# A change to a kernel

A Trainium2 kernel in raw Bass. Each change is traced through the code before it is run; then its result is given, and at the end why.

## The inputs

From the reference program:

~~~python
D_MODEL = 1024
BATCH = 1
SEQ = 256
DEPTH = 2
DEC_BATCH = 8
DEC_SEQ = 8
PAST_LEN = 2048
PAGE_SIZE = 128
MIX_WIDTH = D_MODEL
SGU_HEADS = 4
SGU_WIDTH = MIX_WIDTH // 2
SGU_HEAD_DIM = SGU_WIDTH // SGU_HEADS
CHUNK = 128
POOL_WINDOWS = (2, 4, 8, 16)
POOL_GROUPS = len(POOL_WINDOWS)
POOL_WIDTH = MIX_WIDTH - SGU_WIDTH
POOL_GROUP_DIM = POOL_WIDTH // POOL_GROUPS
POOL_BUF = max(POOL_WINDOWS) - 1
IN_WIDTH = 2 * SGU_WIDTH + POOL_WIDTH
D_FF = 7 * D_MODEL // 2
N_EXPERTS = 8
TOP_K = 2
N_DENSE = (DEPTH + 1) // 2
N_MOE = DEPTH // 2
EPS = 1e-6
kernel_name = 'hybrid_sgu_pool_adaln_decoder_step'
_drawn_inputs = setup_inputs
def setup_inputs(seed: int = 0) -> dict:
    key = jax.random.key(seed)
    ks = jax.random.split(key, 32)
    f32 = jnp.float32
    nrm = lambda k, shape, s: jax.random.normal(k, shape, f32) * s
    gain = lambda k, shape: 1.0 + nrm(k, shape, 0.02)
    return {
        'x_prompt': nrm(ks[0], (BATCH, SEQ, D_MODEL), 1.0),
        'x_sample': nrm(ks[1], (DEC_BATCH, DEC_SEQ, D_MODEL), 1.0),
        'state_pool': nrm(ks[2], (DEPTH, DEC_BATCH, POOL_BUF, POOL_WIDTH), 1.0),
        'c_prompt': nrm(ks[3], (BATCH, D_MODEL), 1.0),
        'c_sample': nrm(ks[4], (DEC_BATCH, D_MODEL), 1.0),
        'norm1_g': gain(ks[5], (DEPTH, D_MODEL)),
        'norm2_g': gain(ks[6], (DEPTH, D_MODEL)),
        'ada_w': nrm(ks[7], (DEPTH, D_MODEL, 6 * D_MODEL), 0.5 * D_MODEL ** -0.5),
        'ada_b': nrm(ks[8], (DEPTH, 6 * D_MODEL), 0.02),
        'w_in': nrm(ks[9], (DEPTH, D_MODEL, IN_WIDTH), D_MODEL ** -0.5),
        'v_norm_g': gain(ks[10], (DEPTH, SGU_WIDTH)),
        'v_norm_b': nrm(ks[11], (DEPTH, SGU_WIDTH), 0.02),
        'sgu_w': nrm(ks[12], (DEPTH, SGU_HEADS, CHUNK, CHUNK), CHUNK ** -0.5),
        'sgu_b': 1.0 + nrm(ks[13], (DEPTH, SGU_HEADS, CHUNK), 0.1),
        'pool_w': nrm(ks[14], (DEPTH, POOL_GROUPS, POOL_GROUP_DIM, POOL_GROUP_DIM), POOL_GROUP_DIM ** -0.5),
        'pool_scale': 1.0 + nrm(ks[15], (DEPTH, POOL_WIDTH), 0.1),
        'branch_a_g': gain(ks[16], (DEPTH, SGU_WIDTH)),
        'branch_b_g': gain(ks[17], (DEPTH, POOL_WIDTH)),
        'w_out': nrm(ks[18], (DEPTH, MIX_WIDTH, D_MODEL), MIX_WIDTH ** -0.5),
        'ffn_w1': nrm(ks[19], (N_DENSE, D_MODEL, D_FF), D_MODEL ** -0.5),
        'ffn_w3': nrm(ks[20], (N_DENSE, D_MODEL, D_FF), D_MODEL ** -0.5),
        'ffn_w2': nrm(ks[21], (N_DENSE, D_FF, D_MODEL), D_FF ** -0.5),
        'router_w': nrm(ks[22], (N_MOE, D_MODEL, N_EXPERTS), D_MODEL ** -0.5),
        'moe_w1': nrm(ks[23], (N_MOE, N_EXPERTS, D_MODEL, D_FF), D_MODEL ** -0.5),
        'moe_w3': nrm(ks[24], (N_MOE, N_EXPERTS, D_MODEL, D_FF), D_MODEL ** -0.5),
        'moe_w2': nrm(ks[25], (N_MOE, N_EXPERTS, D_FF, D_MODEL), D_FF ** -0.5),
        'final_g': gain(ks[26], (D_MODEL,)),
    }
def setup_inputs(seed=0):
    import zlib
    import numpy as np
    out = dict(_drawn_inputs(seed))
    spreads = {}
    factors = {'norm2_g': 3.449,
     'v_norm_g': 2.907,
     'v_norm_b': 2.82,
     'branch_a_g': 6.145,
     'branch_b_g': 6.316,
     'final_g': 2.777}
    for name, (base, spread) in spreads.items():
        noise = np.random.default_rng([zlib.crc32(name.encode()), seed]).standard_normal(out[name].shape)
        drawn = base * np.exp(spread * noise) if base else spread * noise
        out[name] = __import__('jax').numpy.asarray(drawn.astype(out[name].dtype))
    for name, factor in factors.items():
        out[name] = (out[name] * factor).astype(out[name].dtype)
    return out
~~~

## The kernel

This version passes the check below. Parts that the changes do not touch are left out, as marked.

~~~python
from contextlib import ExitStack
import numpy as np
import concourse.bass as bass
import concourse.mybir as mybir
F32 = mybir.dt.float32
F32R = mybir.dt.float32r
I32 = mybir.dt.int32
U32 = mybir.dt.uint32
ALU = mybir.AluOpType
ACT = mybir.ActivationFunctionType
AX = mybir.AxisListType
P = 128
D = 1024
# ... lines 14 to 18 left out
NS_TOK = NSEQ * TS
T = NP_TOK + NS_TOK
VBLK = (0, P, T - P)
BLK = [P, P, NS_TOK]
NBLK = len(BLK)
ROWS = 1 + NSEQ
NMOD = 6 * KD
QROWS = 32
# ... lines 27 to 29 left out
HALF = 512
BUF = 15
WIN = (2, 4, 8, 16)
PADP = 16
DFF = 3584
B = 512
KB = B // P
NSTEP = DFF // B
E = 8
EPS = 1e-6
NV = 84
# ... lines 41 to 48 stand in the diff
GROUP_COLS = 4 * B
GROUPS = [(0, 0, 4), (0, 0, 4), (0, 1, 8), (0, 2, 4), (0, 2, 4), (1, 0, 8), (1, 1, 8), (1, 2, 8)]
GROUP_AT = [sum(n for _, _, n in GROUPS[:g]) for g in range(len(GROUPS) + 1)]
FIRST_A, FIRST_B = 0, 1
SELF_A, SELF_B = [2, 6], [3, 7]
# ... lines 54 to 63 left out
XS_BANK, XS_BANK0, LOGIT_BANK, RANK_BANK, IDX_BANK = (6, 7), (3, 7), 3, 7, 5
ROW_BANK = [6, 7, 7, 7, 4, 7, 4, 7]
TURN_BANK = [5, 7, 5, 1, 4, 5, 5, 5]
KIND = []
START, START_S = {}, {}
n_plain = n_split = 0
for part in PARTS:
# ... lines 71 to 82 left out
U_MOE, S_MOE = len(KIND), n_split
# ... lines 84 to 86 left out
U_FFN = U_OF_SPLIT[S_FFN + 4] - 4
def build_program(nc):
# ... lines 89 to 104 left out
    d['item_rows'] = nc.dram_tensor("item_rows", (NI * P, D), F32, kind="Internal").ap()
# ... lines 106 to 108 left out
def write_program(nc, ctx, d, o):
    def sb(name, shape, dt=F32):
        return ctx.enter_context(nc.sbuf_tensor(name, shape, dt))
    def sem(name):
        return ctx.enter_context(nc.semaphore(name))
# ... lines 114 to 116 left out
    rank, cnt = rk[:, 0:NBLK, :], rk[:, NBLK, :]
    raw = sb("raw", [P, RAW, KB, B])
    w_hi = sb("w_hi", [P, SPL, KB, B], F32R)
    w_lo = sb("w_lo", [P, SPL, KB, B], F32R)
    def views(name, dt, *phases):
        size = max(sum(int(np.prod(sh)) for sh in ph) for ph in phases)
        area = sb(name, [P, size], dt)
        out = []
        for ph in phases:
            at, got = 0, []
            for sh in ph:
                n = int(np.prod(sh))
                v = area[:, at:at + n]
                if len(sh) == 2:
                    v = v.rearrange("p (a b) -> p a b", b=sh[1])
                elif len(sh) == 3:
                    v = v.rearrange("p (a b c) -> p a b c", b=sh[1], c=sh[2])
                got.append(v)
                at += n
            out.append(got)
        return out
# ... lines 138 to 155 left out
    ident = sb("ident", [P, P])
    ones = sb("ones", [P, P])
    below = sb("below", [P, P])
    iota = sb("iota", [P, P])
# ... lines 160 to 165 left out
    first = sb("first", [P, H, PADP])
# ... lines 167 to 182 left out
    eoff = sb("eoff", [P, E])
# ... lines 184 to 198 left out
    ext = run0[:, PAD:]
    ext2 = sb("ext2", [P, E])
    ebase = sb("ebase", [P, E])
    run1 = sb("run1", [P, PAD + E])
    upto = sb("upto", [P, NBLK + 1, E])
    run2 = sb("run2", [P, PAD + E])
# ... lines 205 to 213 stand in the diff
        [(H, T), (NBLK, HALF), (NBLK, HALF), (H, PADP + NP_TOK), (H, PADP + NP_TOK),
         (H, NSEQ, BUF + TS), (H, NSEQ, BUF + TS)],
        [(KD, T), (D,), (H * T + NBLK * D - KD * T - D,), (KB, T)],
        [(NBLK, D), (D,), (B,), (B,), (D,), (D,),
# ... lines 218 to 225 stand in the diff
    fgain = pp[:].rearrange("p a b -> p (a b)")[:, 0:D]
    gt2p = sp_[:].rearrange("p l a b c -> p (l a b c)")[:, 0:D]
    slot_oh = hrow[:, 0:2 * NBLK * P].rearrange("p (q s) -> p q s", s=P)
    oh0 = hrow[:, 2 * NBLK * P:3 * NBLK * P].rearrange("p (b s) -> p b s", s=P)
    xs_scaled = hf[:, :, NP_TOK:T]
    mrow = gt2s[:, 0:3 * P].rearrange("p (j c) -> p j c", c=P)
    scale_s, shift_s = e_y[0:NS_TOK], pp[:].rearrange("p a b -> p (a b)")[0:NS_TOK, 0:D]
    mod_cols = [gain[:, 1, 1].rearrange("p k r -> p (k r)"),
# ... lines 234 to 239 stand in the diff
    vrow = pst[0:NV, 0:DEPTH * P].rearrange("p (a b) -> p a b", b=P)
    NEWROWS = NS_TOK + BUF
    sps = hrow[:, 0:H * NEWROWS].rearrange("p (h t) -> p h t", t=NEWROWS)
    iota_i = rstd[:, 0:P].bitcast(I32)
    ps = ctx.enter_context(nc.psum_tensor("ps", [P, 8, 512], F32))
    raw_in = [sem(f"raw_in{i}") for i in range(RAW)]
    hi_ready = sem("hi_ready")
    lo_ready = sem("lo_ready")
    split_used = sem("split_used")
# ... lines 249 to 324 left out
    s_mm = sem("s_mm")
# ... lines 326 to 331 stand in the diff
    idx_ready = sem("idx_ready")
# ... lines 333 to 340 left out
    gath = sem("gath")
    xs_tr = sem("xs_tr")
    xlo = sem("xlo")
    xhi = sem("xhi")
    e_si = sem("e_si")
    e_mu = sem("e_mu")
    e_tr = sem("e_tr")
    e_hi = sem("e_hi")
    e_lo = sem("e_lo")
    zero_out = sem("zero_out")
    y_cp = sem("y_cp")
    y_out = sem("y_out")
    y_free = sem("y_free")
# ... lines 354 to 378 left out
    def step_units(w1, w3, w2, s):
        up = [wblock(w1, 0, s), wblock(w1, 1, s), wblock(w3, 0, s), wblock(w3, 1, s)] if s < NSTEP else []
        return up + ([wblock(w2, s - 1, 0), wblock(w2, s - 1, 1)] if s else [])
    def dyn_units(w1, w3, w2, s):
        def blk(w, r):
            return w[r * B:(r + 1) * B, bass.ts(s, B)].rearrange("(k p) n -> p k n", p=P)
        down = w2[bass.ts(s - 1, B), :]
# ... lines 386 to 388 left out
    def _(sp):
# ... lines 390 to 394 left out
        def load_ada(g, i0, i1):
            l, part, _ = GROUPS[g]
# ... lines 397 to 454 left out
        with sp.Fori(1, NSTEP) as s:
            for j, src in enumerate(dyn_units(*w, s)):
                sp.wait_ge(lo_ready, s * 6 + (S_FFN + 4 - 6 + j - RAW + 1))
                slot = (U_FFN + 4 + j) % RAW
# ... lines 459 to 462 left out
        def load_item(i, e, j0=0, j1=N_FFN):
            w = (d['moe_w1'][0, e], d['moe_w3'][0, e], d['moe_w2'][0, e])
            def put(j, src, s=None):
                n = i * N_FFN + (S_MOE + j - RAW + 1)
                sp.wait_ge(lo_ready, n if s is None else n + s * 6)
                slot = (U_MOE + j) % RAW
                sp.dma_start(raw[:, slot], src).then_inc(raw_in[slot], 16)
            for j, src in enumerate(step_units(*w, 0)):
                if j0 <= j < j1:
                    put(j, src)
            if j1 < N_FFN:
                return
            with sp.Fori(1, NSTEP) as s:
                for j, src in enumerate(dyn_units(*w, s)):
                    put(4 - 6 + j, src, s)
            for j, src in enumerate(step_units(*w, NSTEP)):
                put(4 + 6 * (NSTEP - 1) + j, src)
        sp.wait_ge(plain_used, n_plain)
        load_item(0, 0, 0, 3)
        sp.wait_ge(rows_cp, 2)
        sp.dma_start(d['mod_rows'].rearrange("j q c -> q j c"), mrow[0:KD * ROWS]).then_inc(rows_out, 16)
        sp.wait_ge(pool_mm, H * DEPTH)
        sp.wait_ge(d_done, DEPTH)
        sp.wait_ge(rows_out, 16)
        for j, (wide, narrow) in enumerate(((scale_row, scale_s), (shift_row, shift_s), (gt2p, gt2s[0:NS_TOK]))):
            by_row = d['mod_rows'][j].rearrange("(k r) c -> r k c", r=ROWS)
            sp.dma_start(wide.rearrange("p (k c) -> p k c", c=P), by_row[0].partition_broadcast(P)).then_inc(rows_in, 16)
            for b in range(NSEQ):
# ... lines 491 to 498 stand in the diff
            with sp.Fori(E, n_items) as i:
                ex = sp.value_load(table[0:1, bass.ds(i - E, 1)], min_val=0, max_val=E - 1)
                load_item(i, ex)
            sp.nop()
        for b in range(NBLK):
            n = BLK[b]
            sp.wait_ge(y_done, b + 1)
            dst = o[0][0, b * P:(b + 1) * P, :] if b < 2 else o[1].rearrange("b t d -> (b t) d")
            sp.dma_start(dst, y1[b][0:n]).then_inc(y_stored, 16)
        sp.wait_ge(y_stored, 16 * NBLK)
# ... lines 509 to 511 left out
    def _(gp):
        steps = [0]
        def step(ins):
            steps[0] += 1
            ins.then_inc(pool_step, 1)
            gp.wait_ge(pool_step, steps[0])
# ... lines 518 to 526 left out
        step(g.affine_select(out=ident[:], in_=ident[:], compare_op=ALU.not_equal, fill=1.0, base=0,
                             pattern=[[-1, P]], channel_multiplier=1))
# ... lines 529 to 557 left out
        for l in range(DEPTH):
# ... lines 559 to 585 left out
            if l + 1 < DEPTH:
# ... lines 587 to 589 left out
                gp.wait_ge(f_silu, 1)
                gp.wait_ge(v_stored, 32 * (l + 1))
# ... lines 592 to 597 stand in the diff
                            x[:, k:k + 2, NP_TOK:T].rearrange("p k (b t) -> p k b t", t=TS),
# ... lines 599 to 613 stand in the diff
            n = BLK[b]
# ... lines 615 to 620 stand in the diff
        gp.wait_ge(slot_nos, 1)
        for q in range(2 * NBLK):
            ins = g.tensor_scalar(slot_oh[:, q, :], iota[:], slot_no[:, q:q + 1], None, ALU.is_equal)
        ins.then_inc(slot_ready, 1)
        gp.wait_ge(counted, 1)
        n_items = gp.value_load(table[0:1, EXTRA_MAX:EXTRA_MAX + 1], min_val=E, max_val=NI)
        gp.wait_ge(tok_out, 16 * NBLK)
# ... lines 628 to 640 stand in the diff
        gp.wait_ge(routed, 1)
        last_item = gp.value_load(table[0:1, EXTRA_MAX + 1:], min_val=E - 1, max_val=NI - 1)
        gp.wait_ge(y_cp, last_item + 1)
        gp.dma_start(d['item_rows'][bass.ts(last_item - 1, P), :], e_y).then_inc(y_out, 16)
        def fetch_outputs(b, j, y, arrived):
            n = BLK[b]
            gp.indirect_dma_start(y[b][0:n], None, d['item_rows'],
                                  bass.IndirectOffsetOnAxis(ap=posi[0:n, j, b:b + 1], axis=0)).then_inc(arrived[b], 16)
        gp.wait_ge(y_out, last_item * 16)
        g.nop().then_inc(y_free, 1)
        gp.wait_ge(pos_int, 1)
        fetch_outputs(0, 0, y0, y_early)
        gp.wait_ge(slot_last, 1)
        gp.dma_start(d['slot_rows'], last_slot[:]).then_inc(slots_out, 16)
        gp.wait_ge(slots_out, 16)
        gp.dma_start(slot_row, d['slot_rows'].rearrange("p b -> (p b)").partition_broadcast(P)).then_inc(slots_in, 16)
        for b in range(1, NBLK):
            gp.wait_ge(lo_ready, n_items * N_FFN + (S_MOE - 46 + 12 * b))
            g.nop().then_inc(steps_done, 1)
            gp.wait_ge(steps_done, b)
            fetch_outputs(b, 0, y0, y_early)
        gp.wait_ge(lo_ready, n_items * N_FFN + (S_MOE - 4))
# ... lines 663 to 667 left out
    def _(act):
# ... lines 669 to 676 left out
        def hi_loop(u0, s0, j, t, per):
            act.wait_ge(raw_in[(u0 + j) % RAW], t * 16 + 16 * ((u0 + j) // RAW + 1))
            act.wait_ge(split_used, per + (s0 + j - SPL + 1))
            a.activation(w_hi[:, (s0 + j) % SPL], raw[:, (u0 + j) % RAW], ACT.Copy).then_inc(hi_ready, 1)
# ... lines 681 to 787 left out
        def project_in_next():
# ... lines 789 to 795 left out
                yb_copy(1, gi)
# ... lines 797 to 803 stand in the diff
            pool_norm(1)
        def mixer(l):
            act.wait_ge(split_used, S_IN[l] + N_IN)
# ... lines 807 to 844 left out
        def ffn_hi(used, mul, out=g_hi):
# ... lines 846 to 899 left out
        for half in range(2):
            cols = slice(half * HALF, (half + 1) * HALF)
# ... lines 902 to 906 left out
        for b in range(NBLK):
# ... lines 908 to 911 left out
            a.activation(x_tok[0:n, b, HALF:D], ps[0:n, 4 + b, :], ACT.Copy).then_inc(xtok_cp, 1)
        act.wait_ge(top_done, 1)
        a.activation(etop[:], dtop[:], ACT.Exp).then_inc(exp_done, 1)
        a.activation(v_std[:, 0:1], eps[:], ACT.Silu).then_inc(y_cp, 1)
        def xs_split_hi(n, banks=XS_BANK):
            for half in range(2):
                act.wait_ge(xs_tr, n + half)
# ... lines 919 to 925 stand in the diff
                hi_loop(U_MOE, S_MOE, j, turn, k)
            def e_silu_step(s):
                act.wait_ge(split_used, i * N_FFN + (S_MOE + 2) if s is None else i * N_FFN + s * 6 + (S_MOE - 2 + 2))
                act.wait_ge(e_mu, i * NSTEP + 1 if s is None else i * NSTEP + s + 1)
                a.activation(e_silu[:], ps[:, 0, :], ACT.Silu).then_inc(e_si, 1)
            def gt_split(n, out):
                act.wait_ge(e_tr, n)
                a.activation(out, ps[:, 2, :].rearrange("p (a b) -> p a b", b=P), ACT.Copy).then_inc(e_hi, 1)
# ... lines 934 to 945 left out
            act.wait_ge(split_used, i * N_FFN + (S_MOE + N_FFN - 4))
            if last:
                gt_split(i * NSTEP + NSTEP, gt2_hi)
                e_up(N_FFN - 1)
                for c in range(2):
# ... lines 951 to 970 stand in the diff
        a.activation(v_std[:, 0:1], eps[:], ACT.Sqrt)
# ... lines 972 to 992 left out
    def _(ve):
# ... lines 994 to 996 left out
        def step(ins):
            steps[0] += 1
            ins.then_inc(dve, 1)
            ve.wait_ge(dve, steps[0])
# ... lines 1001 to 1005 left out
        def lo_loop(u0, s0, j, per):
            ve.wait_ge(hi_ready, per + (s0 + j + 1))
            v.tensor_tensor(w_lo[:, (s0 + j) % SPL], raw[:, (u0 + j) % RAW], w_hi[:, (s0 + j) % SPL].bitcast(F32),
                            ALU.subtract).then_inc(lo_ready, 1)
# ... lines 1010 to 1343 left out
        for k in range(KB, KD, 2):
            if k == KB:
                ve.wait_ge(half_down, 1)
            else:
                ve.wait_ge(split_used, s1 + 38)
# ... lines 1349 to 1353 left out
        v.memset(e_g[:], 0.0).then_inc(e_mu, 1)
        for b in range(NBLK):
# ... lines 1356 to 1364 stand in the diff
        def row_shift(half, b):
            n, cols = BLK[b], slice(half * HALF, (half + 1) * HALF)
            ve.wait_ge(xg_scaled, half * NBLK + b + 1)
            v.tensor_tensor(htok[0:n, b, cols], htok[0:n, b, cols], (shift_row if b < 2 else shift_s)[0:n, cols],
# ... lines 1369 to 1402 left out
        step(v.scalar_tensor_tensor(out=own0[:], in0=rank[:, :, 0], scalar=1.0, in1=chosen[:, :, 0],
                                    op0=ALU.add, op1=ALU.mult))
# ... lines 1405 to 1412 left out
        def xs_split_lo(n, banks=XS_BANK):
            for half in range(2):
                part_k = slice(half * KB, (half + 1) * KB)
                ve.wait_ge(xhi, n + half)
                v.tensor_tensor(xs_lo[:, part_k, :], ps[:, banks[half], :].rearrange("p (b c) -> p b c", c=P),
                                xs_hi[:, part_k, :].bitcast(F32), ALU.subtract).then_inc(xlo, 1)
        xs_split_lo(1, XS_BANK0)
# ... lines 1420 to 1427 stand in the diff
            places = pos[:].rearrange("p j b -> p (j b)")
            step(v.tensor_reduce(places, tmpe[:], AX.X, ALU.add))
            step(v.tensor_tensor(at_least[:], places.unsqueeze(2).to_broadcast([P, 2 * NBLK, NI + 3]),
                                 thr[:].unsqueeze(1).to_broadcast([P, 2 * NBLK, NI + 3]), ALU.is_ge))
# ... lines 1432 to 1435 left out
            v.tensor_tensor(item_id[:], item_id[:], tokid[:].rearrange("p j b -> p (j b)").unsqueeze(2).to_broadcast(
                [P, 2 * NBLK, NI + 2]), ALU.mult).then_inc(slot_nos, 1)
# ... lines 1438 to 1444 left out
        def extra_items():
            item = iota[:, 0:EXTRA_MAX].unsqueeze(2).to_broadcast([P, EXTRA_MAX, E])
# ... lines 1447 to 1453 left out
        def sort_places():
# ... lines 1455 to 1463 left out
            v.tensor_tensor(y_gate[:], part[:, :, 0], part[:, :, 1], ALU.add).then_inc(pos_int, 1)
        def early_part(q):
            b, n = q // 2, BLK[q // 2]
            if q % 2 == 0:
                ve.wait_ge(y_early[b], 16)
                ve.wait_ge(xtok_cp, NBLK)
                step(v.scalar_tensor_tensor(out=y0[b][0:n], in0=y0[b][0:n], scalar=y_gate[0:n, 0, b:b + 1],
# ... lines 1471 to 1476 stand in the diff
            def e_mul(s):
                if s is None:
                    ve.wait_ge(split_used, i * N_FFN + (S_MOE + 4))
                    ve.wait_ge(e_si, i * NSTEP + 1)
                else:
                    ve.wait_ge(split_used, i * N_FFN + s * 6 + (S_MOE - 2 + 4))
                    ve.wait_ge(e_si, i * NSTEP + s + 1)
                v.tensor_tensor(e_g[:], e_silu[:], ps[:, 1, :], ALU.mult).then_inc(e_mu, 1)
# ... lines 1485 to 1516 left out
            else:
                with ve.Fori(1, NSTEP - 1) as s:
                    e_step(s)
# ... lines 1520 to 1535 stand in the diff
        ve.wait_ge(routed, 1)
        e_item(ve.value_load(table[0:1, EXTRA_MAX + 1:], min_val=E - 1, max_val=NI - 1), True)
        ve.wait_ge(slots_in, 16)
        v.tensor_scalar(slot_sel[:, 0:NBLK * P].rearrange("p (b t) -> p b t", t=P),
                        slot_row.rearrange("p (t b) -> p b t", b=NBLK), pidx[:, 0:1], None, ALU.is_equal).then_inc(sel_ready, 1)
        early_part(5)
        for c in range(2):
            cols = slice(c * B, (c + 1) * B)
            ve.wait_ge(last_hi, c + 1)
            v.tensor_tensor(ey_lo[:, cols], ps[:, 3 + c, :], ey_hi[:, cols].bitcast(F32), ALU.subtract).then_inc(last_lo, 1)
        def y_total(b):
            n = BLK[b]
            row = (gt2p if b < 2 else gt2s)[0:n]
            for c in range(2):
                cols = slice(c * B, (c + 1) * B)
# ... lines 1551 to 1569 left out
    def _(pe):
        t_ = nc.tensor
# ... lines 1572 to 1584 left out
        def ada(g, i0, i1):
            n_units = GROUPS[g][2]
            for i in range(i0, i1):
                if i == 0 and g > FIRST_B:
                    pe.wait_ge(row_out, GATE2 if g == NEXT else g)
                u = U_OF_PLAIN[GROUP_AT[g] + i]
                pe.wait_ge(raw_in[u % RAW], 16 * (u // RAW + 1))
                if g <= FIRST_B:
                    pe.wait_ge(half_in[u % RAW], 16 * (u // RAW + 1))
                for j in range(4):
                    k = 2 * i + j // 2 if n_units == 4 else i
                    ins = t_.matmul(ps[QROWS * j:QROWS * (j + 1), ROW_BANK[g], :], cT[:, k, :], raw[:, u % RAW, j, :],
                                    start=(i == 0), stop=(i == n_units - 1))
                ins.then_inc(plain_used, 1)
# ... lines 1599 to 1694 left out
        def p_pass(r, wt, ht, first_, last_, ready=None):
# ... lines 1696 to 1778 left out
        def by_parts(s, turn):
# ... lines 1780 to 1793 left out
                                        start=False, stop=(q == 2 and k == KB - 1))
            ins.then_inc(split_used, 1)
# ... lines 1796 to 1802 stand in the diff
                    ada(SELF_B[1], 2 * j - 6, 2 * j - 4)
                if j == 2:
                    pe.wait_ge(mod_add, SELF_A[1] + 1)
# ... lines 1806 to 1942 left out
        def up(wh, wl, r, bank0, fresh=False, turn=None):
            for k in range(KB):
                kk = r * KB + k
                if turn is not None and k == 2:
                    ada(turn, 6, 8)
                if turn is not None and k == 3:
                    ada_tr(turn)
                if fresh:
                    pe.wait_ge(h_ready, 8 + kk // 2 + 1)
                for m in range(4):
                    mc = slice(m * P, (m + 1) * P)
                    out = ps[:, bank0 + m, 0:T]
                    t_.matmul(out, wh[:, k, mc], h_hi[:, kk, 0:T], start=(kk == 0), stop=False)
                    t_.matmul(out, wh[:, k, mc], h_lo[:, kk, 0:T], start=False, stop=False)
                    ins = t_.matmul(out, wl[:, k, mc], h_hi[:, kk, 0:T], start=False, stop=(kk == KD - 1))
            ins.then_inc(split_used, 1)
        def down(wh, wl, bank0, gh=g_hi, gl=g_lo):
            for k in range(KB):
                for m in range(4):
                    mc = slice(m * P, (m + 1) * P)
                    out = ps[:, bank0 + m, 0:T]
                    t_.matmul(out, wh[:, k, mc], gh[:, k, :], start=(k == 0), stop=False)
                    t_.matmul(out, wh[:, k, mc], gl[:, k, :], start=False, stop=False)
                    ins = t_.matmul(out, wl[:, k, mc], gh[:, k, :], start=False, stop=(k == KB - 1))
            ins.then_inc(split_used, 1)
# ... lines 1968 to 2012 left out
        ins.then_inc(split_used, 1)
        pe.wait_ge(x_new, KD - 1)
        sum_ranges(8, 0, KD - 2)
        ada(SELF_A[1], 0, 1)
# ... lines 2017 to 2023 stand in the diff
        pe.wait_ge(x_new, KD + 3)
# ... lines 2025 to 2043 left out
        last = slice(0, NS_TOK)
# ... lines 2045 to 2051 left out
        for half in range(2):
# ... lines 2053 to 2060 left out
        def xs_transpose():
            for half in range(2):
                for k in range(KB):
                    at = half * HALF + k * P
                    ins = t_.transpose(ps[:, XS_BANK[half], k * P:(k + 1) * P], xs_tok[:, at:at + P], ident[:])
                ins.then_inc(xs_tr, 1)
        def item_tokens():
            pe.wait_ge(slot_ready, 1)
            for q in range(2 * NBLK):
                n = BLK[q % NBLK]
# ... lines 2071 to 2076 stand in the diff
                pe.wait_ge(lo_ready, k + (S_MOE + j + 1))
                return w_hi[:, (S_MOE + j) % SPL], w_lo[:, (S_MOE + j) % SPL]
            def e_up(w, r, bank):
                for k in range(KB):
                    kk = r * KB + k
                    ins = mm3(ps[:, bank, :], xs_hi[:, kk, :], xs_lo[:, kk, :], w[0][:, k, :], w[1][:, k, :],
                              kk == 0, kk == KD - 1)
                ins.then_inc(split_used, 1)
# ... lines 2085 to 2127 left out
            pe.wait_ge(e_lo, i * NSTEP + NSTEP)
            for c in range(2):
                e_down(e_unit(40 + c), c, False, True, gt2_hi, gt2_lo)
# ... lines 2131 to 2137 stand in the diff
        for b in range(NBLK):
            n = BLK[b]
            pe.wait_ge(y_in[b], 16)
            for c in range(2):
                cols, sel = slice(c * B, (c + 1) * B), slot_sel[:, b * P:b * P + n]
# ... lines 2143 to 2156 left out
~~~

## The check

Each version is built for the chip and then run in the instruction-level simulator with its race detector on. The run must end, and the outputs must be finite and agree with the reference within bounds. A version can fail by a data race, a semaphore race, a deadlock, NaN or inf, wrong values, a read of memory that it has not written, or a refusal by the build. The simulator fills memory that was never written with NaN and refuses most reads of bytes that still belong to an earlier tile. The race detector takes semaphore waits and drains, with what follows from them, as order. Queue order serves between TensorE's matmuls and transposes, except in the row-tile case below; on another engine it does not order a compute instruction's write after an earlier compute instruction's read, whatever the distance. It also counts as data races, when nothing orders them, two engines on one PSUM bank and 32-partition quadrant, reads included; two matmuls from different row tiles of one tiling mode into one bank and quadrant; and two Pool instructions in which different Q7 cores both read or both write the same 16 partitions, the cores being counted from each operand's start partition. A wait on an engine's compute instruction covers its earlier compute instructions. Most reads of SBUF or PSUM bytes last written under another tensor's name are refused, padding included.

## Change 1, to the kernel above

~~~diff
--- before.py
+++ after.py
@@ -41,8 +41,10 @@
 R_N1, R_N2, R_ADAB, R_PS, R_AG, R_BG, R_FG = 0, 8, 16, 64, 68, 72, 76
 RAW = 6
 SPL = 3
-EXTRA_MAX = 4
+EXTRA_MAX = 5
 NI = E + EXTRA_MAX
+N_NARROW = 4
+GROUPS_OF = [4] + [3, 3, 3, 3] + [4] * (E - 1 - N_NARROW)
 AHEAD = 2
 PAD = 4
 N_IN, N_OUT, N_FFN = 6, 4, 6 * NSTEP
@@ -205,9 +207,9 @@
     last_at = sb("last_at", [P, 1])
     last_slot = sb("last_slot", [P, NBLK])
     ((x_sq, xtok, _, buf_raw), (gw_raw, _, gs_raw), (uT, v_gelu, v_norm, wa, wb, wsa, wsb), (facc, zero_rows, _, silu_t),
-     (htok, xs_tok, e_silu, e_g, e_y, gt2s, oh, chosen, over1, posn, tmpe, own, later_by,
+     (htok, xs_tok, e_silu, e_g, e_y, gt2s, oh, chosen, over1, posn, tmpe, own, e_over,
       thr, tokid, at_least, item_id, item_no, slot_no,
-      idx_f, posi_f, dsum, y_ss, y_sd, y_rs, later, sooner, place, part, y_gate)) = views(
+      idx_f, posi_f, dsum, y_ss, y_sd, y_rs, later, sooner, place, part, y_gate, e_pairs, e_key, e_at, e_cap, mains_f)) = views(
         "plain", F32,
         [(H * T,), (NBLK, D), (2 * DEPTH * H * P,), (DEPTH, HALF)],
         [(DEPTH * H, P), (H * T + NBLK * HALF - DEPTH * H * P,), (DEPTH * H, P)],
@@ -218,8 +220,9 @@
          (2, NBLK, E), (NBLK, E), (NBLK, E), (NBLK, E), (2 * NBLK, E), (E,), (E,),
          (NI + 3,), (2, NBLK), (2 * NBLK, NI + 3), (2 * NBLK, NI + 2), (2 * NBLK,), (2 * NBLK,),
          (NI + 2,), (2, NBLK), (NBLK,), (NBLK,), (NBLK,), (NBLK,),
-         (NBLK,), (NBLK,), (2, NBLK), (2, 2, NBLK), (2, NBLK)])
+         (NBLK,), (NBLK,), (2, NBLK), (2, 2, NBLK), (2, NBLK), (E, E), (E,), (E,), (E,), (E,)])
     idx, posi = idx_f.bitcast(U32), posi_f.bitcast(U32)
+    mains = mains_f.bitcast(I32)
     g_f = silu_t
     hrow = hf[:].rearrange("p a b -> p (a b)")
     crow, cs_row = hrow[0:ROWS, 0:D], hrow[0:ROWS, D:2 * D]
@@ -234,6 +237,8 @@
                 mod[:, 1, 3 * KD:4 * KD].rearrange("p k r -> p (k r)"),
                 mod[:, 1, 5 * KD:6 * KD].rearrange("p k r -> p (k r)")]
     xrow = x[:].rearrange("p a b -> p (a b)")
+    xs_n = xrow[:, D:2 * D].rearrange("p (k c) -> p k c", c=P)
+    gt_n, gt2_n = (v.rearrange("p (k c) -> p k c", c=P) for v in (xrow[:, 2 * D:2 * D + 3 * P], hrow[:, 2 * D:2 * D + 3 * P]))
     y0 = [htok[:, b, :] for b in range(NBLK)]
     y1 = [hrow[:, 0:D], hrow[:, D:2 * D], xrow[:, 0:D]]
     diag = hrow[:, 2 * D:2 * D + NBLK * P].rearrange("p (b t) -> p b t", t=P)
@@ -326,6 +331,8 @@
     xg_done = sem("xg_done")
     s_cp = sem("s_cp")
     counted = sem("counted")
+    mains_ready = sem("mains_ready")
+    y_out_n = sem("y_out_n")
     fg_in = sem("fg_in")
     slot_ready = sem("slot_ready")
     idx_mm = sem("idx_mm")
@@ -491,8 +498,9 @@
                 sp.dma_start(narrow[b * TS:(b + 1) * TS].rearrange("p (k c) -> p k c", c=P),
                              by_row[1 + b].partition_broadcast(TS)).then_inc(rows_in, 16)
         load_item(0, 0, 3)
-        with sp.Fori(1, E) as e:
-            load_item(e, e)
+        sp.wait_ge(mains_ready, 1)
+        with sp.Fori(1, E) as i:
+            load_item(i, sp.value_load(mains[0:1, bass.ds(i, 1)], min_val=0, max_val=E - 1))
         sp.wait_ge(routed, 1)
         n_items = sp.value_load(table[0:1, EXTRA_MAX:EXTRA_MAX + 1], min_val=E, max_val=E + EXTRA_MAX)
         with sp.If(n_items > E):
@@ -592,6 +600,9 @@
                 step(g.memset(zero_rows, 0.0))
                 for e in range(E - 1, NI):
                     gp.dma_start(d['item_rows'][e * P:(e + 1) * P, :], zero_rows).then_inc(zero_out, 16)
+                for e in range(1, 1 + N_NARROW):
+                    n = GROUPS_OF[e] * QROWS
+                    gp.dma_start(d['item_rows'][e * P + n:(e + 1) * P, :], zero_rows[n:P]).then_inc(zero_out, 16)
         for k in range(0, KD, 2):
             gp.wait_ge(x_new, 2 * KD // 2 + k // 2 + 1)
             g.tensor_tensor(xs_scaled[:, k:k + 2, :].rearrange("p k (b t) -> p k b t", t=TS),
@@ -599,15 +610,36 @@
                             gain[:, 1, 1, k:k + 2, 1:ROWS].unsqueeze(3).to_broadcast([P, 2, NSEQ, TS]),
                             ALU.mult).then_inc(xs_scale, 1)
         gp.wait_ge(rk_ready, 1)
-        step(g.tensor_scalar(ext2[:], cnt[:], float(2 * P), None, ALU.is_gt))
-        step(g.tensor_scalar(ext[:], cnt[:], float(P), None, ALU.is_gt))
+        by_expert, by_place = [P, E, E], iota[:, 0:E].unsqueeze(2).to_broadcast([P, E, E])
+        def row_sums(out):
+            for n in (4, 2):
+                step(g.tensor_tensor(e_pairs[:, :, 0:n], e_pairs[:, :, 0:n], e_pairs[:, :, n:2 * n], ALU.add))
+            step(g.tensor_tensor(out, e_pairs[:, :, 0], e_pairs[:, :, 1], ALU.add))
+        step(g.tensor_scalar(e_key[:], cnt[:], float(E), None, ALU.mult))
+        step(g.tensor_tensor(e_key[:], e_key[:], iota[:, 0:E], ALU.add))
+        step(g.memset(e_key[:, 0:1], -1.0))
+        step(g.tensor_tensor(e_pairs[:], e_key[:].unsqueeze(2).to_broadcast(by_expert),
+                             e_key[:].unsqueeze(1).to_broadcast(by_expert), ALU.subtract))
+        step(g.tensor_scalar(e_pairs[:], e_pairs[:], 0.0, None, ALU.is_gt))
+        row_sums(e_at[:])
+        step(g.tensor_scalar(own[:], e_at[:], float(P), None, ALU.mult))
+        step(g.tensor_scalar(e_cap[:], e_at[:], -0.5 * (N_NARROW + 1), None, ALU.add))
+        step(g.tensor_tensor(e_cap[:], e_cap[:], e_cap[:], ALU.mult))
+        step(g.tensor_scalar(e_cap[:], e_cap[:], 0.25 * N_NARROW * N_NARROW, None, ALU.is_lt))
+        step(g.tensor_scalar(e_cap[:], e_cap[:], float(-QROWS), None, ALU.mult))
+        step(g.tensor_scalar(e_cap[:], e_cap[:], float(P), None, ALU.add))
+        step(g.tensor_tensor(e_over[:], cnt[:], e_cap[:], ALU.subtract))
+        step(g.tensor_scalar(ext2[:], e_over[:], float(P), None, ALU.is_gt))
+        step(g.tensor_scalar(ext[:], e_over[:], 0.0, None, ALU.is_gt))
         step(g.tensor_tensor(ext[:], ext[:], ext2[:], ALU.add))
         step(g.tensor_tensor(run1[:, PAD:], run0[:, PAD - 1:PAD + E - 1], run0[:, PAD - 2:PAD + E - 2], ALU.add))
         step(g.tensor_tensor(run2[:, PAD:], run1[:, PAD:], run1[:, PAD - 2:PAD + E - 2], ALU.add))
         step(g.tensor_tensor(ebase[:], run2[:, PAD:], run2[:, 0:E], ALU.add))
         step(g.tensor_tensor(ext2[:], ebase[:], ext[:], ALU.add))
-        step(g.tensor_scalar(eoff[:], ebase[:], float(P), None, ALU.mult))
-        step(g.tensor_tensor(eoff[:], eoff[:], later_by[:], ALU.add))
+        step(g.tensor_scalar(eoff[:], ebase[:], float(E), None, ALU.add))
+        step(g.tensor_scalar(eoff[:], eoff[:], float(P), None, ALU.mult))
+        step(g.tensor_tensor(eoff[:], eoff[:], own[:], ALU.subtract))
+        step(g.tensor_tensor(eoff[:], eoff[:], e_cap[:], ALU.subtract))
         step(g.tensor_scalar(tab[:, EXTRA_MAX:], ext2[:, E - 1:E], float(E), None, ALU.add))
         g.tensor_copy(table[:, EXTRA_MAX:EXTRA_MAX + 1], tab[:, EXTRA_MAX:]).then_inc(counted, 1)
         for b in range(NBLK):
@@ -615,6 +647,11 @@
             gp.wait_ge(tok_cp, NBLK + b + 1)
             gp.dma_start(d['tok_rows'][b * P:b * P + n, :], htok[0:n, b, :]).then_inc(tok_out, 16)
         gp.dma_start(fgain, d['final_g'].partition_broadcast(P)).then_inc(fg_in, 16)
+        step(g.tensor_tensor(e_pairs[:], by_place, e_at[:].unsqueeze(1).to_broadcast(by_expert), ALU.subtract))
+        step(g.tensor_scalar(e_pairs[:], e_pairs[:], 0.0, None, ALU.is_equal))
+        step(g.tensor_tensor(e_pairs[:], e_pairs[:], iota[:, 0:E].unsqueeze(1).to_broadcast(by_expert), ALU.mult))
+        row_sums(e_key[:])
+        g.tensor_copy(mains[:], e_key[:]).then_inc(mains_ready, 1)
         def fetch():
             gp.indirect_dma_start(xs_tok, None, d['tok_rows'],
                                   bass.IndirectOffsetOnAxis(ap=idx_now[:, 0:1], axis=0)).then_inc(gath, 16)
@@ -628,13 +665,37 @@
         gp.wait_ge(idx_ready, 1)
         step(g.tensor_copy(idx_now[:], idx[:, 1:2]))
         fetch()
-        with gp.Fori(0, n_items - 2) as i:
+        def fetch_next(i):
             gp.wait_ge(xs_tr, i * 2 + 4)
             g.tensor_copy(idx_now[:], idx[:, bass.ds(i + 2, 1)]).then_inc(idx_cp, 1)
             gp.wait_ge(idx_cp, i + 1)
             g.nop().then_inc(idx_seen, 1)
             fetch()
             gp.wait_ge(y_cp, i + 2)
+        def store_narrow(i, g):
+            rows, slots, cols = d['item_rows'][bass.ts(i, P), :], g * QROWS, g * P
+            gp.dma_start(rows[0:slots, :].rearrange("p (c n) -> p c n", c=2)[:, :, 0:cols],
+                         e_y[0:slots, 0:2 * cols].rearrange("p (c n) -> p c n", c=2)).then_inc(y_out, 16)
+            for c in range(2):
+                rest = rows[0:slots, c * B + cols:(c + 1) * B]
+                if g == 3:
+                    rest = rest.rearrange("(t p) n -> p t n", p=QROWS)
+                gp.dma_start(rest, e_y[slots:P, c * cols:(c + 1) * cols].rearrange("p (t n) -> p t n", t=g)
+                             if g == 3 else e_y[slots:P, c * cols:(c + 1) * cols]).then_inc(y_out_n, 16)
+        fetch_next(0)
+        gp.dma_start(d['item_rows'][0:P, :], e_y).then_inc(y_out, 16)
+        gp.wait_ge(y_out, 16)
+        g.nop().then_inc(y_free, 1)
+        def narrow_round(i, groups):
+            fetch_next(i)
+            store_narrow(i, groups)
+            gp.wait_ge(y_out, i * 16 + 16)
+            gp.wait_ge(y_out_n, i * 32)
+            g.nop().then_inc(y_free, 1)
+        with gp.Fori(1, 1 + N_NARROW) as item:
+            narrow_round(item, 3)
+        with gp.Fori(1 + N_NARROW, n_items - 2) as i:
+            fetch_next(i)
             gp.dma_start(d['item_rows'][bass.ts(i, P), :], e_y).then_inc(y_out, 16)
             gp.wait_ge(y_out, i * 16 + 16)
             g.nop().then_inc(y_free, 1)
@@ -797,7 +858,7 @@
             hi_to(s + 5)
             act.wait_ge(split_used, s + 4)
             act.wait_ge(h_ready, 12)
-            act.wait_ge(zero_out, 16 * (EXTRA_MAX + 1))
+            act.wait_ge(zero_out, 16 * (EXTRA_MAX + 1 + N_NARROW))
             a.activation(v_gelu[:], ps[:, 4:4 + NBLK, :], ACT.Gelu_apprx_tanh).then_inc(v_out, 1)
             state_copy(1)
             hi_to(s + 6)
@@ -919,7 +980,41 @@
                 a.activation(xs_hi[:, half * KB:(half + 1) * KB, :],
                              ps[:, banks[half], :].rearrange("p (b c) -> p b c", c=P), ACT.Copy).then_inc(xhi, 1)
         xs_split_hi(1, XS_BANK0)
-        def e_item(i, last):
+        def xs_copy(n):
+            for half in range(2):
+                act.wait_ge(xs_tr, n + half)
+                a.activation(xs_n[:, half * KB:(half + 1) * KB, :],
+                             ps[:, XS_BANK[half], :].rearrange("p (b c) -> p b c", c=P), ACT.Copy).then_inc(xhi, 1)
+        def narrow_item(i, g, next_wide):
+            cols = g * P
+            def silu(n, used):
+                act.wait_ge(split_used, used)
+                act.wait_ge(e_mu, n + 1)
+                a.activation(e_silu[:, 0:cols], ps[:, 0, 0:cols], ACT.Silu).then_inc(e_si, 1)
+            def gt_copy(n, out):
+                act.wait_ge(e_tr, n)
+                a.activation(out[:, 0:g, :], ps[:, 2, 0:cols].rearrange("p (a b) -> p a b", b=P), ACT.Copy).then_inc(e_hi, 1)
+            silu(i * NSTEP, i * N_FFN + (S_MOE + 2))
+            with act.Fori(1, NSTEP) as s:
+                gt_copy(i * NSTEP + s, gt_n)
+                silu(i * NSTEP + s, i * N_FFN + s * 6 + S_MOE)
+            act.wait_ge(split_used, i * N_FFN + (S_MOE + N_FFN - 4))
+            a.nop().then_inc(hi_ready, N_FFN)
+            if next_wide:
+                xs_split_hi(i * 2 + 3)
+            else:
+                xs_copy(i * 2 + 3)
+            gt_copy(i * NSTEP + NSTEP, gt2_n)
+            if next_wide:
+                for j in range(N_FFN, N_FFN + AHEAD):
+                    hi_loop(U_MOE, S_MOE, j, i * (N_FFN // RAW), i * N_FFN - AHEAD)
+            for c in range(2):
+                act.wait_ge(split_used, i * N_FFN + (S_MOE + N_FFN - 1 + c))
+                if c == 0:
+                    act.wait_ge(y_free, i + 1)
+                ins = a.activation(e_y[:, c * cols:(c + 1) * cols], ps[:, 3 + c, 0:cols], ACT.Copy)
+            ins.then_inc(y_cp, 1)
+        def e_item(i, last, next_wide=True):
             def e_up(j, s=None):
                 k = i * N_FFN if s is None else i * N_FFN + s * 6
                 turn = i * (N_FFN // RAW) if s is None else i * (N_FFN // RAW) + s
@@ -951,20 +1046,27 @@
                     act.wait_ge(split_used, i * N_FFN + (S_MOE + N_FFN - 1 + c))
                     a.activation(ey_hi[:, c * B:(c + 1) * B], ps[:, 3 + c, :], ACT.Copy).then_inc(last_hi, 1)
                 return
-            xs_split_hi(i * 2 + 3)
+            if next_wide:
+                xs_split_hi(i * 2 + 3)
+            else:
+                xs_copy(i * 2 + 3)
             gt_split(i * NSTEP + NSTEP, gt2_hi)
             e_up(N_FFN - 1)
-            e_up(N_FFN)
-            e_up(N_FFN + 1)
+            if next_wide:
+                e_up(N_FFN)
+                e_up(N_FFN + 1)
             act.wait_ge(split_used, i * N_FFN + (S_MOE + N_FFN - 1))
             act.wait_ge(y_free, i + 1)
             a.activation(e_y[:, 0:B], ps[:, 3, :], ACT.Copy)
             act.wait_ge(split_used, i * N_FFN + (S_MOE + N_FFN))
             a.activation(e_y[:, B:D], ps[:, 4, :], ACT.Copy).then_inc(y_cp, 1)
-        e_item(0, False)
+        e_item(0, False, False)
         act.wait_ge(counted, 1)
         n_items = act.value_load(table[0:1, EXTRA_MAX:EXTRA_MAX + 1], min_val=E, max_val=NI)
-        with act.Fori(1, n_items - 1) as item:
+        with act.Fori(1, N_NARROW) as item:
+            narrow_item(item, 3, False)
+        narrow_item(N_NARROW, 3, True)
+        with act.Fori(1 + N_NARROW, n_items - 1) as item:
             e_item(item, False)
         act.wait_ge(routed, 1)
         e_item(act.value_load(table[0:1, EXTRA_MAX + 1:], min_val=E - 1, max_val=NI - 1), True)
@@ -1356,9 +1458,7 @@
             ins = v.tensor_scalar(tokid[:, :, b], ident[:, 0:2], 0.0, float(b * P), ALU.mult, ALU.add)
         step(ins)
         v.tensor_tensor(tokid[:], tokid[:], pidx[:, 0:1].unsqueeze(1).to_broadcast([P, 2, NBLK]), ALU.add)
-        v.tensor_scalar(thr[:], iota[:, 0:NI + 3], float(P), None, ALU.mult)
-        v.tensor_scalar(own[:], iota[:, 0:E], float(P), None, ALU.mult)
-        step(v.tensor_scalar(later_by[:], iota[:, 0:E], -float(P), float(P * (E - 1)), ALU.mult, ALU.add))
+        step(v.tensor_scalar(thr[:], iota[:, 0:NI + 3], float(P), None, ALU.mult))
         v.tensor_copy(s_sel[0:ROWS].rearrange("p (b t) -> p b t", t=TS),
                       ident[0:ROWS, 1:ROWS].unsqueeze(2).to_broadcast([ROWS, NSEQ, TS]))
         project_out(1)
@@ -1420,8 +1520,8 @@
         def find_places():
             ve.wait_ge(counted, 1)
             v.tensor_tensor(posn[:], rank[:], own[:].unsqueeze(1).to_broadcast([P, NBLK, E]), ALU.add)
-            step(v.scalar_tensor_tensor(out=over1[:], in0=rank[:], scalar=float(P),
-                                        in1=eoff[:].unsqueeze(1).to_broadcast([P, NBLK, E]), op0=ALU.is_ge, op1=ALU.mult))
+            step(v.tensor_tensor(over1[:], rank[:], e_cap[:].unsqueeze(1).to_broadcast([P, NBLK, E]), ALU.is_ge))
+            step(v.tensor_tensor(over1[:], over1[:], eoff[:].unsqueeze(1).to_broadcast([P, NBLK, E]), ALU.mult))
             step(v.tensor_tensor(posn[:], posn[:], over1[:], ALU.add))
             step(v.tensor_tensor(tmpe[:].rearrange("p (j b) e -> p j b e", j=2), oh[:],
                                  posn[:].unsqueeze(1).to_broadcast([P, 2, NBLK, E]), ALU.mult))
@@ -1471,6 +1571,35 @@
                                             in1=(gt2p if b < 2 else gt2s)[0:n], op0=ALU.mult, op1=ALU.mult))
             else:
                 step(v.tensor_tensor(y0[b][0:n], y0[b][0:n], x_tok[0:n, b, :], ALU.add))
+        def narrow_item(i, g, next_wide):
+            cols = g * P
+            def freed(used):
+                ve.wait_ge(split_used, used)
+                v.nop().then_inc(lo_ready, 1)
+            def e_mul(n):
+                ve.wait_ge(e_si, n)
+                v.tensor_tensor(e_g[:, 0:cols], e_silu[:, 0:cols], ps[:, 1, 0:cols], ALU.mult).then_inc(e_mu, 1)
+            for j in range(4):
+                freed(i * N_FFN + (S_MOE + j + 1))
+            e_mul(i * NSTEP + 1)
+            with ve.Fori(1, NSTEP) as s:
+                for j in range(4):
+                    freed(i * N_FFN + s * 6 + (S_MOE - 2 + j + 1))
+                e_mul(i * NSTEP + s + 1)
+                for j in range(4, 6):
+                    freed(i * N_FFN + s * 6 + (S_MOE - 2 + j + 1))
+            if next_wide:
+                xs_split_lo(i * 2 + 3)
+            else:
+                for half in range(2):
+                    ve.wait_ge(xhi, i * 2 + 3 + half)
+                    v.nop().then_inc(xlo, 1)
+            for j in range(N_FFN - 2, N_FFN):
+                freed(i * N_FFN + (S_MOE + j + 1))
+            v.nop().then_inc(e_lo, NSTEP)
+            if next_wide:
+                for j in range(N_FFN, N_FFN + AHEAD):
+                    lo_loop(U_MOE, S_MOE, j, i * N_FFN)
         def e_item(i, last, first=False):
             def e_lo_unit(j, s=None):
                 lo_loop(U_MOE, S_MOE, j, i * N_FFN if s is None else i * N_FFN + s * 6)
@@ -1520,16 +1649,23 @@
                     e_lo_unit(5, s)
             e_step(NSTEP - 1)
             gt_split(i * NSTEP + NSTEP, gt2_hi, gt2_lo)
-            if not last:
+            if first:
+                for half in range(2):
+                    ve.wait_ge(xhi, i * 2 + 3 + half)
+                    v.nop().then_inc(xlo, 1)
+            elif not last:
                 xs_split_lo(i * 2 + 3)
             e_lo_unit(N_FFN - 1)
-            if not last:
+            if not last and not first:
                 e_lo_unit(N_FFN)
                 e_lo_unit(N_FFN + 1)
         e_item(0, False, True)
         ve.wait_ge(counted, 1)
         n_items = ve.value_load(table[0:1, EXTRA_MAX:EXTRA_MAX + 1], min_val=E, max_val=E + EXTRA_MAX)
-        with ve.Fori(1, n_items - 1) as item:
+        with ve.Fori(1, N_NARROW) as item:
+            narrow_item(item, 3, False)
+        narrow_item(N_NARROW, 3, True)
+        with ve.Fori(1 + N_NARROW, n_items - 1) as item:
             e_item(item, False)
         step(v.tensor_scalar(last_at[:], tab[:, EXTRA_MAX:], -float(P), float(P), ALU.mult, ALU.add))
         v.tensor_scalar(last_slot[:], place[:, 1], last_at[:, 0:1], None, ALU.add).then_inc(slot_last, 1)
@@ -1796,7 +1932,7 @@
         def project_in_next():
             s = S_IN[1]
             by_pairs(2, unit(s), 0)
-            ada(SELF_A[1], 6, 8)
+            ada(SELF_A[1], 5, 8)
             by_parts(s + 1, SELF_A[1])
             for j in range(2, N_IN):
                 if j == 3 or j == 5:
@@ -2017,7 +2153,7 @@
         sum_ranges(8, KD - 2, KD).then_inc(ssum, 1)
         ada(SELF_A[1], 1, 2)
         spread_ranges(2)
-        ada(SELF_A[1], 2, 6)
+        ada(SELF_A[1], 2, 5)
         project_in_next()
         mixer(1)
         project_out(1)
@@ -2071,6 +2207,68 @@
                 ins = t_.matmul(ps[:, IDX_BANK, 0:NI + 2], slot_oh[0:n, q, :], item_id[0:n, q, :], start=(q == 0),
                                 stop=(q == 2 * NBLK - 1))
             ins.then_inc(idx_mm, 1)
+        def narrow_item(i, g):
+            slots, cols = g * QROWS, g * P
+            def weights(j, s=None):
+                slot = (U_MOE + j) % RAW
+                turn = i * (N_FFN // RAW) if s is None else i * (N_FFN // RAW) + s
+                pe.wait_ge(raw_in[slot], turn * 16 + 16 * ((U_MOE + j) // RAW + 1))
+                return raw[:, slot]
+            def products(w, bank, tokens, first_, last_):
+                for k in range(KB):
+                    begin, end = first_ and k == 0, last_ and k == KB - 1
+                    for t in range(g):
+                        t_.matmul(ps[QROWS * t:QROWS * (t + 1), bank, 0:cols], tokens(k, t), w[:, k, 0:cols],
+                                  start=begin, stop=end)
+                    for t in range(g):
+                        if g == 3:
+                            ins = t_.matmul(ps[slots:P, bank, t * P:(t + 1) * P], tokens(k, t), w[:, k, cols:B],
+                                            start=begin and t == 0, stop=end and t == g - 1)
+                        else:
+                            ins = t_.matmul(ps[slots + QROWS * t:slots + QROWS * (t + 1), bank, 0:cols], tokens(k, t),
+                                            w[:, k, cols:B], start=begin, stop=end)
+                ins.then_inc(split_used, 1)
+            def up(w, r, bank):
+                products(w, bank, lambda k, t: xs_n[:, r * KB + k, QROWS * t:QROWS * (t + 1)], r == 0, r == 1)
+            def down(w, c, first_, last_, gt):
+                def tokens(k, t):
+                    if k < g:
+                        return gt[:, k, QROWS * t:QROWS * (t + 1)]
+                    return gt[:, t, slots:P] if g == 3 else gt[:, k - g, slots + QROWS * t:slots + QROWS * (t + 1)]
+                products(w, 3 + c, tokens, first_, last_)
+            def turn_rows(n):
+                pe.wait_ge(e_mu, n + 1)
+                for m in range(g):
+                    ins = t_.transpose(ps[:, 2, m * P:(m + 1) * P], e_g[:, m * P:(m + 1) * P], ident[:])
+                ins.then_inc(e_tr, 1)
+            def narrow_step(s, j0, sreg, first_, tail=False):
+                pe.wait_ge(e_si, i * NSTEP + s)
+                up(weights(j0, sreg), 0, 0)
+                up(weights(j0 + 1, sreg), 1, 0)
+                turn_rows(i * NSTEP + s)
+                if first_:
+                    pe.wait_ge(gath, i * 16 + 16)
+                    xs_transpose()
+                up(weights(j0 + 2, sreg), 0, 1)
+                up(weights(j0 + 3, sreg), 1, 1)
+                pe.wait_ge(e_hi, i * NSTEP + s)
+                if first_:
+                    pe.wait_ge(y_cp, i + 1)
+                down(weights(j0 + 4, sreg), 0, first_, False, gt_n)
+                if tail:
+                    turn_rows(i * NSTEP + s + 1)
+                down(weights(j0 + 5, sreg), 1, first_, False, gt_n)
+            for j in range(4):
+                if j < 2:
+                    pe.wait_ge(xhi, i * 2 + (j + 1))
+                up(weights(j), j % 2, j // 2)
+            narrow_step(1, 4, None, True)
+            with pe.Fori(2, NSTEP - 1) as s:
+                narrow_step(s, -2, s, False)
+            narrow_step(NSTEP - 1, 4 + 6 * (NSTEP - 2), None, False, True)
+            pe.wait_ge(e_hi, i * NSTEP + NSTEP)
+            for c in range(2):
+                down(weights(N_FFN - 2 + c), c, False, True, gt2_n)
         def e_item(i, first=False, last=False):
             def e_unit(j, s=None):
                 k = i * N_FFN if s is None else i * N_FFN + s * 6
@@ -2131,7 +2329,9 @@
         e_item(0, True)
         pe.wait_ge(counted, 1)
         n_items = pe.value_load(table[0:1, EXTRA_MAX:EXTRA_MAX + 1], min_val=E, max_val=E + EXTRA_MAX)
-        with pe.Fori(1, n_items - 1) as item:
+        with pe.Fori(1, 1 + N_NARROW) as item:
+            narrow_item(item, 3)
+        with pe.Fori(1 + N_NARROW, n_items - 1) as item:
             e_item(item)
         pe.wait_ge(routed, 1)
         e_item(pe.value_load(table[0:1, EXTRA_MAX + 1:], min_val=E - 1, max_val=NI - 1), last=True)
~~~

### Trace

**Step 1, hunks in order.**
- Constants: `EXTRA_MAX` 5, `NI` 13, `N_NARROW` 4, `GROUPS_OF`.
- Views: `later_by` becomes `e_over`; `e_pairs, e_key, e_at, e_cap, mains_f` are added in `plain`; `xs_n`, `gt_n` lie in `x`, `gt2_n` in `hf`.
- Semaphores `mains_ready`, `y_out_n`.
- SP: items 1..7 take their expert from `mains`.
- Pool: four more zero DMAs, new places and caps, `mains`, split store loops.
- ACT: `zero_out` target, `xs_copy`, `narrow_item`, `next_wide`.
- DVE: `own`/`later_by` setup removed, `find_places`, `narrow_item`, nops on `lo_ready`, `xlo`, `e_lo`.
- PE: one `ada` unit of group 6 moves behind `by_pairs`; `narrow_item` on banks 0-4, 6, 7.

**Step 2, space.** T is 320. The mixer phase of `plain` needs 1280+3072+2176+1472 = 8000 floats. The last phase is 7168 + 184 of routing arrays (7352), + 283 from `thr` to `y_gate`, + 96 new = 7731. The area stays 8000. `gt_n` ends at 2432 of 2560 in `x`, `gt2_n` likewise in `hf`.

**Step 3, ranking on Pool.** `e_key` = 8·cnt + e, expert 0 forced to -1. `e_pairs[a,b]` is key[a] > key[b]; `row_sums` folds 8 to 4, 2, 1. So `e_at` is an ascending place, distinct, with expert 0 at 0. Each instruction goes through `step`, so the Q7 cores are held. `e_cap`: (place-2.5)² < 4 holds for 1..4 (2.25, 0.25) and fails for 0 and 5 (6.25). Caps are 96 there and 128 elsewhere.

**Step 4, overflow.** An overflowing rank gets rank + own + (ebase+8)·128 - own - cap, which is extra slot rank-cap. Can extras exceed 5? There are 640 assignments. Two narrow overflows force 2·97 + 3·129 = 581, with 59 left: 5 extras. One narrow, three wide and expert 0 need 613: 5 extras. Three narrow overflows leave 349 for three wide experts of at least 97: 4 extras. Five is enough. `own`, `e_cap`, `eoff` all precede `counted`, for which `find_places` waits.

**Step 5, expert table.** `by_place` minus `e_at`, is_equal 0, times iota over experts, summed, gives the expert at each place. `g.tensor_copy(mains[:], e_key[:]).then_inc(mains_ready, 1)` writes all eight words before SP's wait. These Pool lines precede its `slot_nos` wait, and SP queued all of item 0 first, so no cycle appears.

**Step 6, layout.** g = 3. Quadrants 0-2 hold 32 slots each and columns 0:384. Quadrant 3 holds columns 384:512 of group t at columns t·128. Quadrant 3 starts only at k=0, t=0: the Trainium skill's PSUM page says this clears the whole bank in that quadrant, and later matmuls find clear bits and overwrite. Thus t=1,2 at k=0 write, k=1..3 add. Transposing three 128-column blocks gives block m for slots 0:96 and block 3 of group m in columns 96:128; `gt[:, t, slots:P]` selects exactly that. All matmuls span full rows, so no row tiles mix.

**Step 7, PE counts, item 1.** Units 0-3 need `xhi` 3 and 4. Item 0's `xs_copy(3)` supplies them. Step 1 waits `e_si` 8, the first silu, before refilling bank 0. `turn_rows(8)` waits `e_mu` 9; `e_mu` starts at 1 and 8 multiplies have run, so bank 1 is read out before units 6,7. `gath` 32: item 0 comes from `oh0` by the visible names and the first fetch uses `idx[:, 1:2]`, so 32 means item 2 has landed. `y_cp` 2 frees banks 3,4. Middle trip s=3: j0=-2 gives units 16..21. Last: units 34..39, transposes to 14, `e_hi` 14, then 40,41. 4+6·6+2 = 42 units.

**Step 8, are the single buffers overwritten early?** `gt_copy` of step 2 waits `e_tr` i·7+2, and those transposes follow downs 8,9 on PE. `xs_copy` waits `split_used` 38, past all ups reading `xs_n`. `e_mul` at s=1 waits `split_used` 8, past the transposes of the old `e_g`. `gt2_n` is rewritten only an item later. Bank 2 at the tail follows PE's `e_hi` i·7+6. Banks 6,7 are refilled after `xhi` i·2+2, and in narrow hand-overs DVE does not read them.

**Step 9, nops.** The Trainium skill's PSUM page warns that a nop's increment is no completion signal for earlier engine work. `freed` publishes PE's completion, already observed by `ve.wait_ge(split_used, used)`, so it carries the raw release properly. DVE frees 4+36+2 = 42. `hi_ready` jumps 42 after PE unit 37, when item 0's casts are long consumed. `e_lo` jumps 7 and `xlo` 2 per item: item 5 finds 35 and 12. Increments of 42 and 7 are unusual; the overview speaks of steps of 1 for compute semaphores, and no printed line settles whether the builder minds.

**Step 10, hand-over 4 to 5.** ACT's unit 42 waits for raw freed by unit 36, which DVE frees inside its loop, before `xhi`. `hi_ready` reaches 210+S_MOE, then +1, matching `lo_loop`'s 168+43+S_MOE. 42 is divisible by 3 and 6, so slots agree. PE, ACT and DVE all resume wide at 5; the bound `n_items - 1` is at least 7.

**Step 11, stores.** Pool stores item 0, then 1..4 narrow, then from 5. The first DMA writes columns 0:384 and 512:896, the others 384:512 and 896:1024 as [32,3,128] on both sides. Waits at i=1 are `y_out` 32 and `y_out_n` 32; at i=4, 80 and 128: full totals. `narrow_round` uses `g` as the engine; only `store_narrow` shadows it, and it uses `gp`. Zero DMAs: 6+4 = 10, and ACT waits 160.

**Step 12, overlays.** `gt2_n` coincides with `diag`, whose uses are left out. A use before item 0 or a rewrite by DVE after the narrow items would be covered by `split_used`. The last readers of `x` before `xs_n` are partly unseen; the `xtok_cp` copies stand before item 0 on ACT. `thr` now has its own `step`.

**Step 13, `ada`.** Unit 5 of group 6 now follows one split unit. Bank 4's accumulation was already open across that point, and six raw slots leave room for an order swap of one. The unit order is left out.

**Step 14, weighing.** No counter, layout or bank fails. The riskiest new access is PE reading `raw` directly while SP refills it, closed by `ve.wait_ge(split_used, used)` before the `lo_ready` nop. What remains is `diag`, the large increments and the moved `ada` unit. The forecast is that the version passes.

Verdict before the run: it passes the check (chance of passing: 77 in 100).

### Result

The version passed the check. It also gave the right result on a Trainium2 chip.

## Why change 1 passed

A near version failed with a semaphore race:

~~~text
SemaphoreRace: DVE (I-2854) increments semaphore 216:e_lo from 7 to 14 and is not ordered after PE (I-6322)'s wait for it >= 7, which can be met by DVE (I-2833) (incremented it to 7) and also by this update: on hardware the wait may pass after either.
~~~

From that version to this one (the hunks that bear on the fault; 16 others are left out):

~~~diff
--- before.py
+++ after.py
@@ -1570,6 +1579,5 @@
             def e_mul(n):
                 ve.wait_ge(e_si, n)
-                v.tensor_tensor(e_g[:, 0:GCOLS], e_silu[:, 0:GCOLS], ps[:, 1, 0:GCOLS], ALU.mult).then_inc(e_mu, 1)
-            v.nop().then_inc(e_lo, NSTEP)
+                v.tensor_tensor(e_g[:, 0:cols], e_silu[:, 0:cols], ps[:, 1, 0:cols], ALU.mult).then_inc(e_mu, 1)
             for j in range(4):
                 freed(i * N_FFN + (S_MOE + j + 1))
@@ -1589,4 +1597,5 @@
             for j in range(N_FFN - 2, N_FFN):
                 freed(i * N_FFN + (S_MOE + j + 1))
+            v.nop().then_inc(e_lo, NSTEP)
             if next_wide:
                 for j in range(N_FFN, N_FFN + AHEAD):
~~~

The risky part is the bulk credit that keeps `e_lo` in step for the later wide items. In item 0, PE waits `pe.wait_ge(e_lo, i * NSTEP + NSTEP)`, that is 7, before the last two down units. The near version put `v.nop().then_inc(e_lo, NSTEP)` at the top of DVE's `narrow_item`. Nothing there made DVE wait until PE had passed that wait, or until its own increment to 7 had completed. The message names the pair: DVE raises `e_lo` from 7 to 14, unordered after PE's wait for >= 7, which either update can meet. The check refuses such an update when it is ordered after neither the wait nor the increments that the wait counted.

This version places the nop after the last `freed(i * N_FFN + (S_MOE + j + 1))`. For item 1 that waits until `split_used` counts PE's units 40 and 41, which stand behind item 0's `e_lo` wait on PE. The credit is therefore ordered after it. The narrow items have no `e_lo` wait of their own, and item 5 starts from 35.

`a.nop().then_inc(hi_ready, N_FFN)` is a credit of the same kind. In this version it stands behind `e_mu` waits that DVE meets only after item 0's `hi_ready` waits. No printed hunk or message shows where the near version had it. The PSUM page warns that a nop's increment can precede earlier engine work. Whether the early `e_lo` credit would harm a chip was not run.

The trace in hindsight. One sentence of step 4 is false, without effect on its conclusion: two narrow overflows do not force 2·97 + 3·129 = 581. They force only five experts of at least 97, or 485, since a wide expert at 97 has no overflow. Raising all three wide experts to 129 costs 96 more and gives the 581, so five extras is still the most in that case. The pass rests on steps 6 to 11. Step 9 came nearest to the deciding line, yet it only totalled the `e_lo` jumps ("item 5 finds 35"). It never asked whether the jump from 7 to 14 is ordered after PE's wait for 7 or after the increment to 7, which is where the near version failed. It did place the `hi_ready` jump behind PE's unit 37. Recounted, 4+36+2 = 42 frees, 7731 floats in `plain` and five extra items all hold. The result settles the builder's acceptance of increments of 42 and 7, the `diag` overlay of step 12 and the moved `ada` unit of step 13; the last two rested on left-out lines.

To carry over. When skipped work is replaced by a bulk semaphore credit, check for each credit that it is ordered after every earlier wait on that semaphore, or after the increments that wait counts, not only that the totals match.
